# A change to a kernel

A Trainium2 kernel in Tile for eight cores. Each change is traced through the code before it is run; then its result is given, and at the end why.

## The inputs

From the reference program:

~~~python
D_MODEL = 1024
BATCH = 1
SEQ = 512
DEPTH = 2
GRID_W = 64
CTX_LEN = 256
EPS = 1e-6
F_FLOOR = 1e-20
N_MOD = 6
HG_WIDTH = 512
HG_HEADS = 4
HG_DIM = HG_WIDTH // HG_HEADS
CHUNK = 16
SC_WIDTH = 512
SC_HALF = SC_WIDTH // 2
CONV_W = 3
IN_COLS = 5 * HG_WIDTH + 3 * SC_WIDTH
SPLITS = tuple(HG_WIDTH * i for i in range(1, 6)) + (5 * HG_WIDTH + SC_WIDTH, 5 * HG_WIDTH + 2 * SC_WIDTH)
PEER_HEADS = 8
PEER_QDIM = 256
PEER_HALF = PEER_QDIM // 2
N_KEYS = 128
N_EXPERTS = N_KEYS * N_KEYS
PEER_TOPK = 16
PEER_BLOCK = 128
kernel_name = 'hybrid_hgrn2_shortconv_peer_dit'
_drawn_inputs = setup_float32
def setup_float32(seed: int = 0) -> dict:
    key = jax.random.key(0)
    ks = jax.random.split(key, 17)
    nrm = lambda k, shape, scale: jax.random.normal(k, shape, jnp.float32) * scale
    mix_w = HG_WIDTH + SC_WIDTH
    return {
        'x': nrm(ks[0], (BATCH, SEQ, D_MODEL), 1.0),
        'c': nrm(ks[1], (BATCH, D_MODEL), 1.0),
        'ctx': nrm(ks[2], (BATCH, CTX_LEN, D_MODEL), 1.0),
        'c_ctx': nrm(ks[3], (D_MODEL,), 1.0),
        'w_mod': nrm(ks[4], (DEPTH, D_MODEL, N_MOD * D_MODEL), 0.5 * D_MODEL ** -0.5),
        'b_mod': nrm(ks[5], (DEPTH, N_MOD * D_MODEL), 0.01),
        'norm1_g': 1.0 + nrm(ks[6], (DEPTH, D_MODEL), 0.1),
        'norm2_g': 1.0 + nrm(ks[7], (DEPTH, D_MODEL), 0.1),
        'w_in': nrm(ks[8], (DEPTH, D_MODEL, IN_COLS), D_MODEL ** -0.5),
        'conv_w': nrm(ks[9], (DEPTH, CONV_W, SC_WIDTH), CONV_W ** -0.5),
        'w_out': nrm(ks[10], (DEPTH, mix_w, D_MODEL), mix_w ** -0.5),
        'lb_logits': nrm(ks[11], (DEPTH, 2, HG_WIDTH), 0.5),
        'peer_wq': nrm(ks[12], (DEPTH, D_MODEL, PEER_HEADS * PEER_QDIM), D_MODEL ** -0.5),
        'peer_subkeys': nrm(ks[13], (DEPTH, PEER_HEADS, 2, N_KEYS, PEER_HALF), PEER_HALF ** -0.5),
        'peer_u': nrm(ks[14], (DEPTH, N_EXPERTS, D_MODEL), D_MODEL ** -0.5),
        'peer_v': nrm(ks[15], (DEPTH, N_EXPERTS, D_MODEL), PEER_HEADS ** -0.5),
        'final_g': 1.0 + nrm(ks[16], (D_MODEL,), 0.1),
    }
def setup_float32(seed=0):
    import zlib
    import numpy as np
    out = dict(_drawn_inputs(seed))
    spreads = {}
    factors = {'ctx': 32.958, 'c_ctx': 21.648}
    for name, (base, spread) in spreads.items():
        noise = np.random.default_rng([zlib.crc32(name.encode()), seed]).standard_normal(out[name].shape)
        drawn = base * np.exp(spread * noise) if base else spread * noise
        out[name] = __import__('jax').numpy.asarray(drawn.astype(out[name].dtype))
    for name, factor in factors.items():
        out[name] = (out[name] * factor).astype(out[name].dtype)
    return out
def setup_inputs():
    return {k: jnp.asarray(v).astype(jnp.bfloat16) for k, v in setup_float32(0).items()}
~~~

## The kernel

This version passes the check below. Parts that the changes do not touch are left out, as marked.

~~~python
import numpy as np
from concourse import mybir
import concourse.bass as bass
BF = mybir.dt.bfloat16
F32 = mybir.dt.float32
I32 = mybir.dt.int32
A = mybir.AluOpType
AF = mybir.ActivationFunctionType
AX = mybir.AxisListType
ET = mybir.EngineType
RG = [list(range(8))]
EPS = 1e-6
# ... lines 13 to 28 left out
def body(tc, ins, outs):
    nc = tc.nc
    V, S, G, T = nc.vector, nc.scalar, nc.gpsimd, nc.tensor
    dma = nc.sync.dma_start
    pid = nc.sync.partition_id()
    def ag(o, i, pat="R p f -> S p R f"):
        with tc.collective(replica_groups=RG, shared_outs=[o], sems=1) as cc:
            (r,) = cc.sems
            inc = cc.remote_dma_broadcast_einops(o, i, remote_sem=r, repeat=pat)
            cc.wait_inc(r, inc, acquire=[o])
    def a2a(o, i, pat="R p S f -> S p R f"):
        with tc.collective(replica_groups=RG, shared_outs=[o], sems=1) as cc:
            (r,) = cc.sems
            inc = cc.remote_dma_broadcast_einops(o, i, remote_sem=r, rearrange=pat)
            cc.wait_inc(r, inc, acquire=[o])
    def rs(o, i, pat="R p S f -> S p f"):
        with tc.collective(replica_groups=RG, shared_outs=[o], shared_ins=[i], sems=1) as cc:
            (r,) = cc.sems
            inc = cc.remote_dma_broadcast_einops(o, i, remote_sem=r, reduce=pat, op=A.add)
            cc.wait_inc(r, inc, acquire=[o], acquire_for_writing=[i])
    def bc(ap, dim, shape):
        return ap.unsqueeze(dim).broadcast_to(shape)
# ... lines 51 to 62 left out
    c_mat = nc.inline_tensor(
        np.stack([np.eye(128), np.eye(128)[::-1], np.full((128, 128), 1 / 1024.0), np.full((128, 128), 1 / 128.0)], 1)
        .astype(np.float32), name="c_mat")
    c_ik = nc.inline_tensor(np.broadcast_to(np.arange(128, dtype=np.float32)[None, :], (128, 128)).copy(), name="c_ik")
    c_i = nc.inline_tensor(np.broadcast_to(np.arange(128, dtype=np.int32)[None, :], (128, 128)).copy(), name="c_i")
    pos = np.arange(NC_)
    c_pi = nc.inline_tensor(np.broadcast_to(pos.astype(np.int32)[None], (128, NC_)).copy(), name="c_pi")
    c_pf = nc.inline_tensor(
        np.broadcast_to(np.stack([(NC_ - pos) * 16384.0, (NC_ - pos) * 2.0])[None], (128, 2, NC_)).astype(np.float32).copy(),
        name="c_pf")
    with tc.sbuf_pool(name="pers", bufs=1) as P, tc.psum_pool(name="psa", bufs=3) as PA, tc.psum_pool(name="psb", bufs=5) as PB:
# ... lines 74 to 77 left out
        xT = P.tile([128, 8, 96], F32, name="xT")
        hx = P.tile([128, 8, 64], BF, name="hx")
        hc = P.tile([128, 8, 32], BF, name="hc")
        hq = P.tile([128, 8, 96], BF, name="hq")
        HXs = [P.tile([128, 8, 4, 64], BF, name=f"HX{i}") for i in range(2)]
        HC = P.tile([128, 8, 8, 32], BF, name="HC")
        MA = P.tile([128, 16, 2], F32, name="MA")
        MB = P.tile([128, 8, 20], F32, name="MB")
# ... lines 86 to 107 left out
        WV = P.tile([128, 8, 128], BF, name="WV")
        WC = P.tile([128, 8, 128], BF, name="WC")
        WG = P.tile([128, 8, 512], BF, name="WG")
        WO = P.tile([128, 8, 1024], BF, name="WO")
        epsT = P.tile([128, 1], F32, name="epsT")
        V.memset(epsT[:], EPS)
        scr = P.tile([1, 64], F32, name="scr")
        ngate = [0]
        ident, J, on1024, on128 = mat[:, 0, :], mat[:, 1, :], mat[:, 2, :], mat[:, 3, :]
        wq = R1[:].rearrange("p (k c) -> p k c", k=8)
        VV = RV[:].rearrange("p (j d) -> p j d", j=16)
        def mod(l, g, c):
            t, i = (MD1, g) if l else ((MA, g) if g < 2 else (MD0, g - 2))
            return t[:, 8 * i:8 * i + 8, c]
# ... lines 122 to 137 left out
        def load_w2(l):
            dma(out=WO[:], in_=ins["w_out"][l].rearrange("(k p) d -> p k d", p=128))
        uns = {}
        def load_un(l, j):
            un = P.tile([128, 1024], BF, name="un", tag="un", bufs=3)
# ... lines 143 to 146 left out
        def load_q(l, qs):
            wv_ = ins["peer_wq"][l].rearrange("(k p) c -> p k c", p=128)
            for q in qs:
                dma(out=wq[:, :, 512 * q:512 * q + 512], in_=wv_[:, :, 512 * q:512 * q + 512])
# ... lines 151 to 153 left out
        def sumsq(a, b, halves=False):
            sq = P.tile([128, 8, 96], BF, name="sq", tag="sq", bufs=1)
            p = psB([128, 96])
            for (k0, k1) in ([(0, 4), (4, 8)] if halves else [(0, 8)]):
                S.activation(sq[:, k0:k1, a:b], xT[:, k0:k1, a:b], AF.Square)
                for k in range(k0, k1):
                    T.matmul(p[:, a:b], lhsT=on1024, rhs=sq[:, k, a:b], start=k == 0, stop=k == 7)
            return p
        def pow_rstd(dst, src):
            S.activation(dst, src, AF.Ln, bias=epsT[:])
            S.activation(dst, dst, AF.Exp, scale=-0.5)
        def warm(rhs, n):
            p = psB([128, 512])
            for _ in range(n):
                T.matmul(p[:], lhsT=ident, rhs=rhs, start=True, stop=True)
        def table(name):
            S.preload_act_table_set(name)
        def gate(ap):
            i = ngate[0]
            ngate[0] += 1
            dma(out=scr[0:1, i:i + 1].bitcast(ap.dtype) if ap.dtype != BF else scr[0:1, i:i + 1].bitcast(BF)[:, 0:1], in_=ap)
        SEGX, SEGC = (0, 64, 0), (64, 96, 1)
        def squares(a, b):
            sq = P.tile([128, 8, 96], BF, name="sq", tag="sq", bufs=1)
            for k0 in (0, 4):
                S.activation(sq[:, k0:k0 + 4, a:b], xT[:, k0:k0 + 4, a:b], AF.Square)
# ... lines 180 to 185 left out
        def norm_seg(l, gs, seg, after, post=None, split=False):
            norm_b(norm_a(l, gs, seg), after, post, split)
        def norm_a(l, gs, seg):
            a, b, c = seg
            sq = squares(a, b)
            xa = P.tile([128, 8, 64], F32, name="xa", tag="xa", bufs=1)
            V.tensor_tensor(out=xa[:, :, 0:b - a], in0=xT[:, :, a:b], in1=bc(mod(l, gs, c), 2, [128, 8, b - a]), op=A.mult)
            return l, gs, seg, sq, xa
        def norm_b(args, after, post=None, split=False):
            l, gs, (a, b, c), sq, xa = args
            n = b - a
            p = meansq(sq, a, b)
            rt = P.tile([128, 96], F32, name="rt", tag="rt", bufs=1)
            pow_rstd(rt[:, a:b], p[:, a:b])
            if post is not None:
                post()
            d = hc if c else hx
            for E_, k0, k1 in ([(V, 0, 4), (G, 6, 8), (V, 4, 6)] if split else [(V, 0, 4), (V, 4, 8)]):
                E_.tensor_tensor(out=xa[:, k0:k1, 0:n], in0=xa[:, k0:k1, 0:n], in1=bc(rt[:, a:b], 1, [128, k1 - k0, n]), op=A.mult)
                E_.tensor_tensor(out=d[:, k0:k1], in0=xa[:, k0:k1, 0:n], in1=bc(mod(l, gs - 1, c)[:, k0:k1], 2, [128, k1 - k0, n]), op=A.add)
            after()
        def norm2(l, gs, fill):
            rt = P.tile([128, 96], F32, name="rt", tag="rt", bufs=1)
            xa = P.tile([128, 8, 64], F32, name="xa", tag="xa", bufs=1)
            xac = P.tile([128, 8, 32], F32, name="xac", tag="xac", bufs=1)
            p = sumsq(0, 96, True)
            V.tensor_tensor(out=xa[:], in0=xT[:, :, 0:64], in1=bc(mod(l, gs, 0), 2, [128, 8, 64]), op=A.mult)
            G.tensor_tensor(out=xac[:], in0=xT[:, :, 64:96], in1=bc(mod(l, gs, 1), 2, [128, 8, 32]), op=A.mult)
            pow_rstd(rt[:], p[:])
            fill()
            G.tensor_tensor(out=xac[:], in0=xac[:], in1=bc(rt[:, 64:96], 1, [128, 8, 32]), op=A.mult)
            V.tensor_tensor(out=xa[:], in0=xa[:], in1=bc(rt[:, 0:64], 1, [128, 8, 64]), op=A.mult)
            V.tensor_tensor(out=hq[:, :, 0:64], in0=xa[:], in1=bc(mod(l, gs - 1, 0), 2, [128, 8, 64]), op=A.add)
            G.tensor_tensor(out=hq[:, :, 64:96], in0=xac[:], in1=bc(mod(l, gs - 1, 1), 2, [128, 8, 32]), op=A.add)
            S.activation(hx[:], hq[:, :, 0:64], AF.Copy)
            S.activation(hc[:], hq[:, :, 64:96], AF.Copy)
# ... lines 222 to 224 left out
        def ag_x(with_c=False):
            parts = [(HXs[i][:], hx[:, 4 * i:4 * i + 4, :]) for i in range(2)]
            if with_c:
                parts.append((HC[:], hc[:]))
            with tc.collective(replica_groups=RG, shared_outs=[o for o, _ in parts], sems=len(parts)) as cc:
                sems = cc.sems
                incs = [cc.remote_dma_broadcast_einops(o.rearrange("p r k t -> p r (k t)"), i.rearrange("p k t -> p (k t)"),
# ... lines 232 to 239 stand in the diff
            S.dma_start(out=xin[64:96], in_=ins["ctx"][0])
            table("sigmoid_and_others")
            cnd = R.tile([128, 2, 8], BF, name="cnd")
            rowsA = R.tile([18, 128], BF, name="rowsA")
            rowsB = R.tile([42, 128], BF, name="rowsB")
            V.memset(rowsB[:], 0.0)
            matf = R.tile([128, 4, 128], F32, name="matf")
            G.dma_start(out=matf[:], in_=c_mat[:])
# ... lines 248 to 255 left out
            G.dma_start(out=rowsA[2:18], in_=ins["norm1_g"].rearrange("l (k p) -> (l k) p", p=128))
# ... lines 257 to 259 left out
            dma(out=hvt[64:128].unsqueeze(1), in_=c_hv[bass.ds(pid, 1)].rearrange("o c t -> c o t"))
            ikf = P.tile([128, 128], F32, name="ikf")
            def bulk1():
                gate(MA[0:1, 0:1, 0])
                load_wb(0)
                dma(out=mask[:], in_=c_mask[:])
                gate(HXs[1][0:1, 0, 0, 0:1])
                dma(out=wmB0, in_=wms[0][:, :, bass.ds(pid * 512 + 2048, 512)])
                dma(out=wmB1, in_=wms[1][:, :, bass.ds(pid * 768, 768)])
                load_wc(0)
                dma(out=ikf[:], in_=c_ik[:])
# ... lines 271 to 279 stand in the diff
                G.dma_start(out=rowsB[34:36, 64 * d:64 * d + 64], in_=ins["lb_logits"][:, d, :])
            G.dma_start(out=rowsB[36:42, 64:128], in_=ins["conv_w"].rearrange("l t c -> (l t) c"))
            V.tensor_copy(mat[:], matf[:])
            sg = R.tile([128, 2, 8], F32, name="sg")
            S.activation(sg[:], cnd[:], AF.Sigmoid)
            table("natural_log_exp_and_others")
# ... lines 286 to 290 left out
            V.tensor_copy(xT[:], pt[:])
# ... lines 292 to 299 left out
            msA = R.tile([128, 4], F32, name="msA")
            V.tensor_tensor(out=msA[:].rearrange("p (g c) -> p g c", c=2), in0=pm[:], in1=bc(ng[:, 0:2], 2, [128, 2, 2]), op=A.add)
            rt0 = R.tile([128, 96], F32, name="rt0")
            xa0 = R.tile([128, 8, 96], F32, name="xa0")
            pow_rstd(rt0[:], pss[:])
            table("sigmoid_and_others")
            for (a, b, c) in (SEGX, SEGC):
                V.tensor_tensor(out=xa0[:, :, a:b], in0=xT[:, :, a:b], in1=bc(rt0[:, a:b], 1, [128, 8, b - a]), op=A.mult)
            ag(MA[:].rearrange("p (r j) c -> p r (j c)", r=8), msA[:])
            V.tensor_scalar(out=MA[:, 8:16, :], in0=MA[:, 8:16, :], scalar1=1.0, scalar2=None, op0=A.add)
            V.tensor_tensor(out=MA[:, 8:16, :], in0=MA[:, 8:16, :], in1=bc(ng[:, 2:10], 2, [128, 8, 2]), op=A.mult)
            for (a, b, c), d, fn in ((SEGX, hx, ag_x), (SEGC, hc, ag_c)):
                for E_, k0, k1 in ([(V, 0, 8)] if c else [(V, 0, 4), (G, 6, 8), (V, 4, 6)]):
                    E_.tensor_tensor(out=xa0[:, k0:k1, a:b], in0=xa0[:, k0:k1, a:b], in1=bc(mod(0, 1, c)[:, k0:k1], 2, [128, k1 - k0, b - a]), op=A.mult)
                    E_.tensor_tensor(out=d[:, k0:k1], in0=xa0[:, k0:k1, a:b], in1=bc(mod(0, 0, c)[:, k0:k1], 2, [128, k1 - k0, b - a]), op=A.add)
                fn()
                S.activation(hq[:, :, a:b], d[:], AF.Copy)
            bulk1()
# ... lines 318 to 324 stand in the diff
            V.tensor_tensor(out=lbd[:], in0=ng[:, 53:54], in1=ng[:, 52:53], op=A.subtract)
            S.activation(lb[:, 0:1], lbd[:], AF.Sigmoid)
# ... lines 327 to 332 left out
            def taps(l):
                G.tensor_tensor(out=dg[64:128, l], in0=bc(ident[64:128, 64:128], 1, [64, 9, 64]), in1=bc(cw[64:128, l], 2, [64, 9, 64]), op=A.mult)
# ... lines 335 to 342 left out
                    for k in range(8):
                        T.matmul(pm[:, i, :], lhsT=w[:, k, :], rhs=csP[:, k, :], start=k == 0, stop=k == 7)
# ... lines 345 to 351 stand in the diff
                for t, i, n in ((MD0, 2, 28), (MD1, 1, 10), (MD1, 4, 36)):
                    m_ = t[:, 8 * i:8 * i + 8, :]
                    G.tensor_scalar(out=m_, in0=m_, scalar1=1.0, scalar2=None, op0=A.add)
                    G.tensor_tensor(out=m_, in0=m_, in1=bc(ng[:, n:n + 8], 2, [128, 8, 2]), op=A.mult)
# ... lines 356 to 361 left out
        def sk_ev():
            for q, pk in skp:
                S.activation(skT[:].rearrange("q h (a n) -> q n (h a)", n=16)[:, 8 * q:8 * q + 8, :], pk[:], AF.Copy)
            skp.clear()
        def mixer(l, X, ctx_path):
            full = l == 0
            nl = 96 if full else 64
            xr_ = HXk
            cr_ = lambda k: HC[:, :, k, :]
            def projx(W, m, k0=0, k1=8, p=None):
                if p is None:
                    p = psA([128, 8, 64])
                for k in range(k0, k1):
                    T.matmul(p[0:m], lhsT=W[:, k, 0:m], rhs=xr_(k), start=k == 0, stop=k == 7)
                return p[:].rearrange("p r t -> p (r t)") if k1 == 8 else p
# ... lines 377 to 382 left out
            kf = X.tile([128, 768], F32, name="kf") if not full else None
# ... lines 384 to 392 left out
            m = 1
            while m < 128:
# ... lines 395 to 406 stand in the diff
            og = X.tile([128, 4, nl], F32, name="og")
            osq = X.tile([128, 4, nl], BF, name="osq")
            orc = X.tile([128, 4, nl], BF, name="orc")
            ro = X.tile([128, 4 * nl], F32, name="ro")
            gps = []
            def gate_mm(h):
                if h == 0:
                    gps.append(psA([128, 4, 96]))
                pg = gps[0]
                for k in range(8):
# ... lines 417 to 428 stand in the diff
                zgate_b(a, b)
            def zgate_a(p, a, b):
                sl = slice(b - 1, a - 1 if a else None, -1)
                kd = KS if full else kf
# ... lines 433 to 436 left out
            def zgate_b(a, b):
                if full:
                    V.tensor_scalar(out=f[:, a:b], in0=f[:, a:b], scalar1=1e-20, scalar2=None, op0=A.max)
                else:
                    V.tensor_scalar(out=f[:, a:b], in0=f[:, a:b], scalar1=lb[:, 1:2], scalar2=lb[:, 0:1], op0=A.mult, op1=A.add)
                    V.tensor_scalar(out=f[:, a:b], in0=f[:, a:b], scalar1=1e-20, scalar2=None, op0=A.max)
                    V.tensor_scalar(out=KS[:, a:b], in0=kf[:, a:b], scalar1=lb[:, 1:2], scalar2=None, op0=A.mult)
            def qev(p, a, b):
                sl = slice(b - 1, a - 1 if a else None, -1)
                if full:
                    V.tensor_copy(Q0[0:64, a:b], p[0:64])
                else:
                    S.activation(Q0[0:64, a:b], p[0:64], AF.Copy)
                if full and a:
                    V.tensor_copy(Q0[64:128, sl], p[0:64])
                else:
                    S.activation(Q0[64:128, sl], p[0:64], AF.Copy)
# ... lines 454 to 456 left out
            qev(qx, 256, 768)
            S.activation(cg[64:128, 0:512], qx[64:128], AF.Copy)
# ... lines 459 to 466 stand in the diff
            def vcp():
                S.activation(vT[:, 0:256], projc(WV, 128), AF.Copy)
            def qmul(g):
                if full and g == GX:
                    return
                a, b = 128 * g[0], 128 * g[1]
                (G if g == GC else V).tensor_tensor(out=QP[:, a:b], in0=Q0[:, a:b], in1=f[:, a:b], op=A.mult)
            def upd(g, m, q=True, E_=None):
                E_ = E_ or (G if g == GC else V)
# ... lines 476 to 479 left out
                E_.tensor_tensor(out=kv[:, :, 0, :], in0=kv[:, :, 0, :], in1=bc(tv[:, :, 1], 2, [128, n, m]), op=A.mult)
                if q:
                    qv = QP[:, a:b].rearrange("p (n w m) -> p n w m", w=2, m=m)
                    E_.tensor_tensor(out=qv[:, :, 1, :], in0=qv[:, :, 1, :], in1=bc(tv[:, :, 0], 2, [128, n, m]), op=A.mult)
                E_.tensor_tensor(out=tots[m][:, a // (2 * m):b // (2 * m)], in0=tv[:, :, 0], in1=tv[:, :, 1], op=A.mult)
            def lev_mm(g, m):
# ... lines 486 to 489 left out
                for d in range(2):
                    dk = slice(64 * d, 64 * d + 64)
# ... lines 492 to 510 left out
            def lev_cp(g, m, pds):
                a, b = g
                nt = b - a
                for d, pd in enumerate(pds):
                    if m <= 16:
                        li = 0 if m == 0 else m.bit_length()
                        V.copy_predicated(out=AD[:, d, a:b, :], mask=bc(mask[:, li, :], 1, [128, nt, 32]), data=pd[:])
                    elif m == 32:
                        for b2 in range(2):
                            S.activation(AT[64 * b2:64 * b2 + 32, d, a:b, 64 * b2 + 32:64 * b2 + 64], pd[64 * b2:64 * b2 + 32], AF.Copy)
                    else:
                        S.activation(AT[0:64, d, a:b, 64:128], pd[0:64], AF.Copy)
                if m == 16:
                    late.append(g)
                elif m == 32 and not full:
                    for (a, b) in late:
                        ad_copies(G.tensor_copy, a, b)
# ... lines 528 to 530 left out
            def vals_t(g):
                pvt = psB([128, 4, 128], BF)
                for n, p in enumerate(range(*g)):
                    T.transpose(pvt[:, n, :], vT[:, 128 * p:128 * p + 128], ident)
                S.activation(v[:, g[0]:g[1], :], pvt[:, 0:g[1] - g[0], :], AF.Copy)
            def vals_r(g):
                prx = psB([128, 4, 128])
                T.matmul(prx[:, 0:g[1] - g[0]], lhsT=J, rhs=v[:, g[0]:g[1], :], start=True, stop=True)
                S.activation(vr[:, g[0]:g[1], :], prx[:, 0:g[1] - g[0]], AF.Copy)
            hvs = {}
            def cx_ev(cx):
                hvs[0] = cx
            def cut_proj(W, m, ev, n=4):
# ... lines 544 to 548 left out
                        st_[0] = p
                    else:
                        ev(p)
# ... lines 552 to 563 stand in the diff
                pg_ = pc[:].rearrange("p (r w) -> p r w", w=64)
                D = lambda i: dg[64:128, l, i, :]
                T.matmul(pc[:], lhsT=D(1), rhs=u[64:128, 0:512], start=True, stop=False)
                T.matmul(pg_[:, :, 1:64], lhsT=D(3), rhs=ug[:, :, 0:63], start=False, stop=False)
                hvs[2] = pc
            def conv2x_b():
                pc = hvs[2]
# ... lines 571 to 573 left out
                T.matmul(pg_[:, :, 0:63], lhsT=D(5), rhs=ug[:, :, 1:64], start=False, stop=False)
                T.matmul(pc[:, 64:512], lhsT=D(6), rhs=u[64:128, 0:448], start=False, stop=False)
                T.matmul(pc[:, 0:448], lhsT=D(8), rhs=u[64:128, 64:512], start=False, stop=True)
# ... lines 577 to 583 stand in the diff
                T.matmul(pc[:], lhsT=D(1), rhs=u[64:128, 512:768], start=True, stop=False)
                T.matmul(pc[:, 1:256], lhsT=D(0), rhs=u[64:128, 512:767], start=False, stop=False)
                T.matmul(pc[:, 0:255], lhsT=D(2), rhs=u[64:128, 513:768], start=False, stop=True)
                hvs[3] = pc
# ... lines 588 to 594 stand in the diff
                pd = lev_mm(g, m)
                pend.append((g, m, pd))
            def flush(keep):
                while len(pend) > keep:
                    lev_cp(*pend.pop(0))
            def chain(groups, items, per, slots=None, last={}):
                bud = [0.0]
                def slot():
                    if slots is not None:
                        for fn in slots.pop(0):
# ... lines 605 to 640 left out
                while m < 128:
                    for g in groups:
# ... lines 643 to 648 left out
                        else:
                            kt_ev(list(range(*g))[:3 if g == GX else 2], 0 if g == GX else 1)
# ... lines 651 to 656 left out
                assert not slots
            def ocv_mul():
                ocvx()
# ... lines 660 to 671 stand in the diff
                for n, p in enumerate(ps_):
                    T.transpose(pk[:, n, :], KS[:, 128 * p:128 * p + 128], ident)
                if gi:
                    V.tensor_copy(KT[:, ps_[0]:ps_[-1] + 1, :], pk[:, 0:len(ps_), :])
                else:
                    S.activation(KT[:, ps_[0]:ps_[-1] + 1, :], pk[:, 0:len(ps_), :], AF.Copy)
# ... lines 678 to 684 left out
            def states(plc, plx):
                tot = tots[64]
                for p in range(5):
# ... lines 688 to 690 left out
                    else:
                        V.scalar_tensor_tensor(out=ST[:, p, :], in0=ST[:, p - 1, :], scalar=tot[:, p:p + 1], in1=pl, op0=A.mult, op1=A.add)
                    S.activation(SF[0:64, p + 1, :], ST[0:64, p, :], AF.Copy)
                    S.activation(SB[64:128, p + 1, :], ST[64:128, p, :], AF.Copy)
# ... lines 695 to 707 left out
            if full:
# ... lines 709 to 711 left out
                qev(qc, 0, 256)
                S.activation(cg[64:128, 512:768], qc[64:128], AF.Copy)
# ... lines 714 to 725 stand in the diff
                def zcp():
                    zgate_a(projc(WZ, 128), 0, 256)
                def zcd():
                    V.tensor_scalar(out=f[:, 0:256], in0=f[:, 0:256], scalar1=lb[:, 1:2], scalar2=lb[:, 0:1], op0=A.mult, op1=A.add)
                    V.tensor_scalar(out=f[:, 0:256], in0=f[:, 0:256], scalar1=1e-20, scalar2=None, op0=A.max)
                    for p in range(2):
                        fr = f[:, 128 * p + 127:(128 * p - 1 if p else None):-1]
                        V.tensor_tensor_scan(WS[:, p, 127::-1], fr, zs[:], 1.0, A.mult, A.add)
# ... lines 734 to 737 left out
                zs = X.tile([128, 128], F32, name="zs")
                G.memset(WS[:], 1.0)
# ... lines 740 to 748 stand in the diff
                kt_ev([0, 1], 1)
                po = psA([128, 4, 128])
                for i in range(4):
                    outs_a(i, 2, 4, po)
            if full:
# ... lines 754 to 764 left out
            if not full:
                for h in range(4):
                    gate_mm(h)
                gate_ev()
            if full:
                for i in range(2):
                    outs_b(i, 0, 2, pc_)
                S.activation(osb[:, :, 64:96], pc_[:].rearrange("p i (h t) -> p (i h) t", h=4), AF.Copy)
            for i in range(4):
                outs_b(i, 2, 4, po)
            S.activation(osb[:, 0:4, 0:64], po[:, 0:2].rearrange("p i (h t) -> p (i h) t", h=2), AF.Copy)
            V.tensor_copy(osb[:, 4:8, 0:64], po[:, 2:4].rearrange("p i (h t) -> p (i h) t", h=2))
            a2a(opr[:], osb[:])
            cvv = cvr[:].rearrange("p (q w) t -> p q w t", w=2)
# ... lines 779 to 791 stand in the diff
                load_q(0, (2,))
                for j in range(3):
                    load_un(0, j)
                load_q(0, (1, 3))
            else:
                gate(opr[0:1, 0, 0:1])
                load_q(1, (3,))
            for dt in range(8):
                for k in range(4):
                    T.matmul(py[dt // 4][:, dt % 4, 0:nl], lhsT=WO[:, 4 + k, 128 * dt:128 * dt + 128], rhs=cv2[:, k, :], start=k == 0 and dt % 4 == 0, stop=False)
            warm(WO[:, 0, 0:512], 3 if full else 1)
            ov = opr[:].rearrange("p (h w) t -> p h w t", w=2)
            V.tensor_tensor(out=osum[:], in0=ov[:, :, 0, :], in1=ov[:, :, 1, :], op=A.add)
# ... lines 805 to 812 stand in the diff
            sk_t(l, 0)
            sk_t(l, 1)
            sk_ev()
            warm(WO[:, 0, 0:512], 2)
            V.tensor_tensor(out=orc[:], in0=og[:], in1=ro3, op=A.mult)
            for dt in range(8):
                for k in range(4):
                    T.matmul(py[dt // 4][:, dt % 4, 0:nl], lhsT=WO[:, k, 128 * dt:128 * dt + 128], rhs=orc[:, k, :], start=False, stop=k == 3 and dt % 4 == 3)
            for hf in range(2):
                t = X.tile([128, 4, nl], F32, name="gt", tag=f"gt{hf}")
                for a, b, c in ((SEGX, SEGC) if full else (SEGX,)):
                    V.tensor_tensor(out=t[:, :, a:b], in0=py[hf][:, :, a:b], in1=bc(mod(l, 2, c)[:, 4 * hf:4 * hf + 4], 2, [128, 4, b - a]), op=A.mult)
                V.tensor_tensor(out=xT[:, 4 * hf:4 * hf + 4, 0:nl], in0=xT[:, 4 * hf:4 * hf + 4, 0:nl], in1=t[:], op=A.add)
            pre = lambda: (u_t(l, 0), u_t(l, 1))
            if full:
# ... lines 828 to 832 left out
            warm(WO[:, 0, 0:512], 3)
        uTs = {}
        def u_t(l, j):
# ... lines 836 to 839 left out
            uT = P.tile([128, 8, 128], BF, name="uT", tag="uT", bufs=3)
            if j % 3 == 2:
                V.tensor_copy(uT[:], pu[:])
            else:
                S.activation(uT[:], pu[:], AF.Copy)
# ... lines 845 to 850 left out
        def u_release(l):
            gate(HXs[1][0:1, 0, 0, 0:1])
# ... lines 853 to 855 left out
        def u_loads(l, j):
# ... lines 857 to 860 left out
            elif l == 0 and j in (3, 7, 9, 11):
                {3: load_wa, 7: load_wb, 9: load_wc, 11: load_w2}[j](1)
        def peer(l, X, hook, last=None):
            full = l == 0
            NT = 96 if full else 64
            nhp = 12 if full else 8
# ... lines 867 to 869 left out
            for n, q in enumerate((0, 2, 1, 3)):
                pq = psA([128, 4, 96])
                for i in range(4):
                    for k in range(8):
                        T.matmul(pq[:, i, 0:NT], lhsT=wq[:, k, 512 * q + 128 * i:512 * q + 128 * i + 128], rhs=(hq[:, k, :] if full else hx[:, k, :]), start=k == 0, stop=k == 7)
# ... lines 875 to 1005 left out
            def batch(c, s):
# ... lines 1007 to 1016 left out
                def later():
# ... lines 1018 to 1021 left out
                    for w in range(CT // 4):
                        pg = psB([128, 4, 128])
                        for i in range(4):
                            t = 4 * w + i
                            T.matmul(pg[:, i, :], lhsT=e2[:, :, t], rhs=e1[:, :, t], start=True, stop=True)
                        q0 = CT * s + 4 * w
                        o = gs_[:, :, :, q0:q0 + 4].rearrange("p s i t -> p t (s i)")
                        S.activation(o, pg[:], AF.Copy)
                    if s == nb_[c] - 1:
                        if c:
                            mults(c - 1)
                        gr = X.tile([128, 8, 16, 32], BF, name="GR", tag="GR", bufs=1)
                        gr = gr[:].rearrange("p s i t -> p (s i t)")[:, 0:128 * n].rearrange("p (s i t) -> p s i t", s=8, i=16)
                        a2a(gr.rearrange("p r i t -> p r (i t)"), gs_.rearrange("p s i t -> p s (i t)"))
# ... lines 1036 to 1056 left out
            def u_m(j):
# ... lines 1058 to 1062 left out
                if full:
                    pz = psA([128, 8, 32])
                    for k in range(8):
                        T.matmul(pz[:], lhsT=uT[:, k, :], rhs=HC[:, :, k, :], start=k == 0, stop=k == 7)
                    S.activation(act[:, j, :, 64:96], pz[:], AF.Gelu)
            ustep = 3.6 if full else 2.7
# ... lines 1069 to 1081 left out
            table("natural_log_exp_and_others")
            yrs = {}
            def send(c, ys):
                n = chunks[c][1] - chunks[c][0]
                if c == 2 and last is not None:
                    yr = P.tile([128, 8, 32], BF, name="YR", tag="YR", bufs=2)
                    yrs[c] = yr[:].rearrange("p d t -> p (d t)")[:, 0:8 * n].rearrange("p (d t) -> p d t", d=8)
                    last(yrs[c].rearrange("p d t -> p (d t)"), ys.rearrange("p s d t -> p s (d t)"))
                    return
                yr = P.tile([128, 8, 32], BF, name="YR", tag="YR", bufs=2)
# ... lines 1092 to 1103 stand in the diff
                    return
                done.add(c)
                a, b = chunks[c]
# ... lines 1107 to 1110 left out
            pumps = {(0, 0): 3, (0, 1): 3, (0, 2): 0, (0, 3): 3} if full else {(0, 0): 3}
            pump(3)
            for c, (a, b) in enumerate(chunks):
                n = b - a
                mults(c)
                ys = X.tile([128, 8, 8, 32], BF, name="YS", tag="YS", bufs=2)
                ys = ys[:].rearrange("p s d t -> p (s d t)")[:, 0:64 * n].rearrange("p (s d t) -> p s d t", s=8, d=8)
                for d2 in range(4):
                    py = psA([128, 2, 8, n])
                    for dd in range(2):
                        dt = 2 * d2 + dd
                        for j in range(16):
                            T.matmul(py[:, dd], lhsT=VV[:, j, 128 * dt:128 * dt + 128], rhs=act[:, j, :, a:b], start=j == 0, stop=j == 15)
                    if d2 == 1 and (c == 1 or c and full):
                        finish(c - 1)
                        hook(c, 0)
                    S.activation(ys[:, :, 2 * d2:2 * d2 + 2, :].rearrange("p s d t -> p d s t"), py[:], AF.Copy)
                    if d2 == 2 and c < 2:
                        if ("r", c + 1) not in GSs:
# ... lines 1130 to 1146 stand in the diff
            def hook0(c, i):
                if c == 1 and i == 0:
                    load_next()
                if c == 2 and i == 0:
                    nrm[1] = norm_a(1, 1, SEGX)
# ... lines 1152 to 1178 stand in the diff
            mixer(1, X, (ctx_a, ctx_b))
        FIN = [(0, 32, 0), (32, 56, 32), (56, 64, 64)]
        def final_a(h):
            a, b, _ = FIN[h]
            sq = squares(a, b)
            xa = P.tile([128, 8, 64], F32, name="xa", tag="xa", bufs=1)[:, :, 0:b - a]
            V.tensor_tensor(out=xa, in0=xT[:, :, a:b], in1=bc(ng[:, 44:52], 2, [128, 8, b - a]), op=A.mult)
            return sq, xa
        def final_b(h, X, sq, xa):
            a, b, _ = FIN[h]
            p = meansq(sq, a, b)
            rt = X.tile([128, 32], F32, name=f"rtf{h}")
            pow_rstd(rt[:, 0:b - a], p[:, a:b])
            ob = X.tile([128, 8, 32], BF, name=f"ob{h}")
            return lambda: (V.tensor_tensor(out=ob[:, :, 0:b - a], in0=xa, in1=bc(rt[:, 0:b - a], 1, [128, 8, b - a]), op=A.mult), ob)[1]
        def final_c(h, ob):
            a, b, q0 = FIN[h]
            q = slice(q0, q0 + b - a)
            pts = []
            for k0 in (0, 4):
                pt = psB([96, 4, 128], BF)
                for k in range(4):
                    T.transpose(pt[q, k, :], ob[:, k0 + k, 0:b - a], ident)
                pts.append(pt)
            return pts
        def final_d(h, pts):
            a, b, q0 = FIN[h]
            q = slice(q0, q0 + b - a)
# ... lines 1207 to 1215 left out
        def last_send(o, i):
            with tc.collective(replica_groups=RG, shared_outs=[WO[0:32], o], shared_ins=[i], sems=2) as cc:
                s1, s2 = cc.sems
                i1 = cc.remote_dma_broadcast_einops(WO[0:32], ot0, remote_sem=s1, repeat="R p f -> S p R f")
                i2 = cc.remote_dma_broadcast_einops(o, i, remote_sem=s2, reduce="R p S f -> S p f", op=A.add)
                cc.wait_inc(s2, i2, acquire=[o], acquire_for_writing=[i])
                cc.wait_inc(s1, i1, acquire=[WO[0:32]])
            out_dma(0)
        with tc.sbuf_pool(name="fin", bufs=1, reuse_waits="tile") as F, tc.sbuf_pool(name="peer1", bufs=1, reuse_waits="tile") as X:
# ... lines 1225 to 1234 left out
            warm(busy, 4)
# ... lines 1236 to 1238 left out
            warm(busy, 4)
            finish1(2)
            ob2 = final_b(2, F, *final_a(2))
            warm(busy, 2)
# ... lines 1243 to 1248 left out
~~~

## The check

Each version is built for the chip and then run in the instruction-level simulator with its race detector on. The run must end, and the outputs must be finite and agree with the reference within bounds. A version can fail by a data race, a semaphore race, a deadlock, NaN or inf, wrong values, a read of memory that it has not written, or a refusal by the build. The simulator fills memory that was never written with NaN and refuses most reads of bytes that still belong to an earlier tile. Tile gives a tile its slot at its first write; tiles of one tag take their slots in the order in which the code first writes them, while other ready work may be reordered; a deadlock over slots is found when the kernel is built.

## Change 1, to the kernel above

~~~diff
--- before.py
+++ after.py
@@ -232,8 +232,13 @@
                                                        remote_sem=sm, repeat="R p f -> S p R f") for sm, (o, i) in zip(sems, parts)]
                 for sm, inc, (o, _) in zip(sems, incs, parts):
                     cc.wait_inc(sm, inc, acquire=[o])
-        def ag_c():
-            ag(HC[:].rearrange("p r k t -> p r (k t)"), hc[:].rearrange("p k t -> p (k t)"))
+        def ag_c(mid=lambda: None):
+            o, i = HC[:].rearrange("p r k t -> p r (k t)"), hc[:].rearrange("p k t -> p (k t)")
+            with tc.collective(replica_groups=RG, shared_outs=[o], sems=1) as cc:
+                (r,) = cc.sems
+                inc = cc.remote_dma_broadcast_einops(o, i, remote_sem=r, repeat="R p f -> S p R f")
+                mid()
+                cc.wait_inc(r, inc, acquire=[o])
         with tc.sbuf_pool(name="pro", bufs=1) as R:
             xin = R.tile([96, 1024], BF, name="xin")
             S.dma_start(out=xin[0:64], in_=ins["x"][0])
@@ -271,9 +276,8 @@
                 dma(out=pi[:], in_=c_pi[:])
                 dma(out=pf[:], in_=c_pf[:])
                 dma(out=ii[:], in_=c_i[:])
+                load_w2(0)
                 load_sk(0)
-                load_q(0, (0,))
-                load_w2(0)
             G.dma_start(out=rowsB[10:26], in_=ins["norm2_g"].rearrange("l (k p) -> (l k) p", p=128))
             G.dma_start(out=rowsB[26:34], in_=ins["final_g"].rearrange("(k p) -> k p", p=128))
             for d in range(2):
@@ -318,7 +322,7 @@
             prw2 = psB([128, 42], BF)
             T.transpose(prw2[:], rowsB[:], ident[0:42, 0:42])
             V.tensor_copy(ng[:, 18:60], prw2[:])
-            warm(hx[:].rearrange("p k t -> p (k t)"), 9)
+            warm(hx[:].rearrange("p k t -> p (k t)"), 6)
             for t in (AD, AT, SF, SB):
                 V.memset(t[:], 0.0)
             lbd = P.tile([128, 1], F32, name="lbd")
@@ -345,7 +349,7 @@
             def mods_ag():
                 msB = P.tile([128, 20], F32, name="msB")
                 V.tensor_tensor(out=msB[:].rearrange("p (g c) -> p g c", c=2), in0=mb[0][:], in1=bc(ng[:, 18:28], 2, [128, 10, 2]), op=A.add)
-                ag(MB[:], msB[:])
+                return msB
             def mods_b2():
                 G.tensor_copy(MD0[:].rearrange("p (r j) c -> p r (j c)", r=8), MB[:, :, 0:8])
                 G.tensor_copy(MD1[:].rearrange("p (r j) c -> p r (j c)", r=8), MB[:, :, 8:20])
@@ -395,12 +399,13 @@
                 tots[m] = X.tile([128, 768 // (2 * m)], F32, name=f"tot{m}")
                 m *= 2
             cg = X.tile([128, 768], F32, name="cg")
-            bg = X.tile([64, 768], F32, name="bg")
+            bg = X.tile([128, 768], F32, name="bg")
             u = X.tile([128, 768], BF, name="u")
             ocv = X.tile([64, 8, nl], BF, name="ocv")
             cvr = X.tile([64, 8, nl], BF, name="cvr")
             cv2 = X.tile([128, 4, nl], BF, name="cv2")
             gs = X.tile([128, 4, nl], F32, name="gs")
+            gl = X.tile([128, 4, nl], F32, name="gl") if full else None
             osb = X.tile([128, 8, nl], F32, name="osb")
             opr = X.tile([128, 8, nl], F32, name="opr")
             osum = X.tile([128, 4, nl], F32, name="osum")
@@ -417,12 +422,12 @@
                     T.matmul(pg[:, h, 0:nl], lhsT=WG[:, k, 128 * h:128 * h + 128], rhs=(hq[:, k, :] if full else hx[:, k, :]), start=k == 0, stop=k == 7)
                 if h == 3 and full:
                     S.activation(gs[:], pg[:, :, 0:nl], AF.Exp, scale=-1.0)
+                    S.activation(gl[:], pg[:, :, 0:nl], AF.Copy)
                     S.activation(gs[:], gs[:], AF.Copy, bias=1.0)
+                    G.tensor_tensor(out=gs[:], in0=gl[:], in1=gs[:], op=A.divide)
                 elif h == 3:
                     S.activation(gs[:], pg[:, :, 0:nl], AF.Sigmoid)
             def gate_ev():
-                if full:
-                    V.reciprocal(gs[:], gs[:])
                 V.tensor_tensor(out=gs[:], in0=gps[0][:, :, 0:nl], in1=gs[:], op=A.mult)
             def zgate(p, a, b):
                 zgate_a(p, a, b)
@@ -459,8 +464,8 @@
             if full:
                 V.tensor_tensor(out=QP[:, 256:768], in0=Q0[:, 256:768], in1=f[:, 256:768], op=A.mult)
             else:
+                table("natural_log_exp_and_others")
                 ctx_path[0]()
-                table("natural_log_exp_and_others")
             GX, GC = (2, 6), (0, 2)
             def vx_ev(p):
                 S.activation(vT[:, 256:768], p, AF.Copy)
@@ -552,12 +557,16 @@
                 return [(1.7 / n, lambda i=i: piece(i)) for i in range(n)]
             def ux():
                 V.tensor_tensor(out=u[64:128, 0:512], in0=hvs[0][64:128], in1=cg[64:128, 0:512], op=A.mult)
-                S.activation(bg[:, 0:512], hvs[0][0:64], AF.Copy)
+                S.activation(bg[0:64, 0:512], hvs[0][0:64], AF.Copy)
+            def ux_a():
+                S.activation(bg[:, 0:512], hvs[0], AF.Copy)
+            def ux_b():
+                G.tensor_tensor(out=u[64:128, 0:512], in0=bg[64:128, 0:512], in1=cg[64:128, 0:512], op=A.mult)
             def conv1c():
                 hvs[1] = projc(WC, 128)
             def uc():
                 V.tensor_tensor(out=u[64:128, 512:768], in0=hvs[1][64:128], in1=cg[64:128, 512:768], op=A.mult)
-                S.activation(bg[:, 512:768], hvs[1][0:64], AF.Copy)
+                S.activation(bg[0:64, 512:768], hvs[1][0:64], AF.Copy)
             def conv2x_a():
                 pc = psA([64, 512])
                 ug = u[64:128, 0:512].rearrange("p (r w) -> p r w", w=64)
@@ -577,7 +586,7 @@
             def ocvx():
                 pc = hvs[2]
                 V.tensor_tensor(out=ocv[:, :, 0:64], in0=pc[:].rearrange("p (r t) -> p r t", t=64),
-                                in1=bg[:, 0:512].rearrange("p (r t) -> p r t", t=64), op=A.mult)
+                                in1=bg[0:64, 0:512].rearrange("p (r t) -> p r t", t=64), op=A.mult)
             def conv2c():
                 pc = psA([64, 256])
                 D = lambda i: dg[64:128, l, i, :]
@@ -588,7 +597,7 @@
             def ocvc():
                 pc = hvs[3]
                 V.tensor_tensor(out=ocv[:, :, 64:96], in0=pc[:].rearrange("p (r t) -> p r t", t=32),
-                                in1=bg[:, 512:768].rearrange("p (r t) -> p r t", t=32), op=A.mult)
+                                in1=bg[0:64, 512:768].rearrange("p (r t) -> p r t", t=32), op=A.mult)
             pend = []
             late = []
             def step(g, m, nxt):
@@ -660,12 +669,18 @@
                 if full:
                     ocvc()
             def ocv_send():
-                a2a(cvr[:], ocv[:])
                 if full:
-                    mods_ag()
+                    msB = mods_ag()
+                    with tc.collective(replica_groups=RG, shared_outs=[cvr[:], MB[:]], sems=2) as cc:
+                        s1, s2 = cc.sems
+                        i1 = cc.remote_dma_broadcast_einops(cvr[:], ocv[:], remote_sem=s1, rearrange="R p S f -> S p R f")
+                        i2 = cc.remote_dma_broadcast_einops(MB[:], msB[:], remote_sem=s2, repeat="R p f -> S p R f")
+                        cc.wait_inc(s1, i1, acquire=[cvr[:]])
+                        cc.wait_inc(s2, i2, acquire=[MB[:]])
                 else:
-                    gate(cvr[0:1, 0, 0:1])
-                    load_q(1, (1,))
+                    a2a(cvr[:], ocv[:])
+                gate(cvr[0:1, 0, 0:1])
+                load_q(l, (0 if full else 1,))
             def kt_ev(ps_, gi):
                 ps_ = list(ps_)
                 pk = psB([128, 4, 128], BF)
@@ -714,12 +729,13 @@
                 table("natural_log_exp_and_others")
                 wv_ = cut_proj(WV, 128, vx_ev)
                 items = cut_proj(WC, 128, cx_ev) + wv_ + [(0, ux), (0.85, conv1c), (0.3, lambda: vals_t(GX)), (0.85, vcp), (0, uc), (0.3, lambda: vals_r(GX))] \
-                    + [(0.5, conv2x_a), (0.15, lambda: vals_t(GC)), (0.7, conv2x_b), (0.2, lambda: vals_r(GC)), (0.4, conv2c), (0, ocv_mul)] \
+                    + [(0.5, conv2x_a), (0.15, lambda: vals_t(GC)), (0.7, conv2x_b), (0.2, lambda: vals_r(GC)), (0.4, conv2c)] \
                     + [(0.5, lambda h=h: mods_b(h)) for h in range(3)]
                 def last_x():
                     mods_b(3)
                     ad_copies(lambda o, i: S.activation(o, i, AF.Copy), *GC)
                     ad_copies(V.tensor_copy, *GX)
+                    ocv_mul()
                 chain([GX, GC], items, 0.65, last={GX: last_x, GC: lambda: mods_b(4)})
                 ocv_send()
             else:
@@ -740,9 +756,11 @@
                 G.memset(zs[:], 0.0)
                 ctx_b = ctx_path[1]
                 cx, vv = [fn for _, fn in cut_proj(WC, 128, cx_ev)], [fn for _, fn in cut_proj(WV, 128, vx_ev)]
-                slots = [cx[0:2], cx[2:3], [cx[3], ctx_b], [vv[0], ux], vv[1:3], [vv[3], conv2x_a], [conv2x_b, lambda: vals_t(GX)],
-                         [ocv_mul, ocv_send, zcp, lambda: vals_r(GX)], [vcp], [lambda: vals_t(GC)]]
+                slots = [cx[0:2], cx[2:3], [cx[3], lambda: ctx_b(ux_a, ux_b)], [vv[0]], vv[1:3], [vv[3], conv2x_a], [conv2x_b, lambda: vals_t(GX)],
+                         [zcp, lambda: vals_r(GX)], [vcp], [lambda: vals_t(GC)]]
                 chain([GX], None, 0, slots)
+                ocv_mul()
+                ocv_send()
                 zcd()
                 plx = loc_mm([2, 3, 4])
                 vals_r(GC)
@@ -779,13 +797,13 @@
             V.tensor_copy(cv2[64:128], cvv[:, :, 1, :])
             S.activation(cv2[0:64], cvv[:, :, 0, :], AF.Copy)
             if full:
+                mods_b2()
                 for h in range(4):
                     gate_mm(h)
             else:
                 table("natural_log_exp_and_others")
             py = [psA([128, 4, 96]) for _ in range(2)]
             if full:
-                mods_b2()
                 taps(1)
                 G.tensor_copy(ik[:], bc(ikf[:], 2, [128, 128, CT]))
                 gate(opr[0:1, 0, 0:1])
@@ -805,8 +823,6 @@
             V.tensor_tensor(out=osq[:], in0=osum[:], in1=osum[:], op=A.mult)
             pn = psB([128, 4, 96])
             T.matmul(pn[:, :, 0:nl], lhsT=on128, rhs=osq[:], start=True, stop=True)
-            if full:
-                gate_ev()
             V.tensor_tensor(out=og[:], in0=osum[:], in1=gs[:], op=A.mult)
             ro3 = ro[:].rearrange("p (h t) -> p h t", h=4)
             pow_rstd(ro3, pn[:, :, 0:nl])
@@ -1092,12 +1108,17 @@
                 yr = yr[:].rearrange("p d t -> p (d t)")[:, 0:8 * n].rearrange("p (d t) -> p d t", d=8)
                 rs(yr.rearrange("p d t -> p (d t)"), ys.rearrange("p s d t -> p s (d t)"))
                 yrs[c] = yr
-            def finish(c, V=V):
+            def finish(c, V=V, k0=0, k1=8):
                 a, b = chunks[c]
-                yr = yrs[c]
-                t = P.tile([128, 8, 32], F32, name="yt", tag="yt", bufs=1)[:, :, 0:b - a]
-                V.tensor_tensor(out=t, in0=yr, in1=bc(mod(l, 5, 1 if a >= 64 else 0), 2, [128, 8, b - a]), op=A.mult)
-                V.tensor_tensor(out=xT[:, :, a:b], in0=xT[:, :, a:b], in1=t, op=A.add)
+                yr = yrs[c][:, k0:k1]
+                t = P.tile([128, 8, 32], F32, name="yt", tag="yt", bufs=1)[:, k0:k1, 0:b - a]
+                V.tensor_tensor(out=t, in0=yr, in1=bc(mod(l, 5, 1 if a >= 64 else 0)[:, k0:k1], 2, [128, k1 - k0, b - a]), op=A.mult)
+                V.tensor_tensor(out=xT[:, k0:k1, a:b], in0=xT[:, k0:k1, a:b], in1=t, op=A.add)
+            def send_half(h, ys):
+                k = slice(4 * h, 4 * h + 4)
+                if h == 0:
+                    yrs[2] = P.tile([128, 8, 32], BF, name="YR", tag="YR", bufs=2)
+                rs(yrs[2][:, k].rearrange("p d t -> p (d t)"), ys[:, :, k, :].rearrange("p s d t -> p s (d t)"))
             done = set()
             def mults(c):
                 if c in done:
@@ -1130,17 +1151,28 @@
                             pump(0)
                         mults(c + 1)
                     pump(pumps.get((c, d2), 0))
+                    if full and c == 2 and d2 == 2:
+                        send_half(0, ys)
+                        finish(2, G, 0, 4)
+                        hook(c, 9)
                     if full and c == 2 and d2 == 1:
                         hook(c, 1)
                     elif d2 >= 2 and (c == 1 or c and full):
                         hook(c, d2 - 1)
-                send(c, ys)
+                if full and c == 2:
+                    send_half(1, ys)
+                else:
+                    send(c, ys)
             return finish
         def load_next():
             load_sk(1)
             for j in range(3):
                 load_un(1, j)
         nrm = {}
+        def ctx_0(k0, k1):
+            if k0 == 0:
+                nrm[0] = P.tile([128, 8, 32], F32, name="xac", tag="xac", bufs=1)
+            G.tensor_tensor(out=nrm[0][:, k0:k1], in0=xT[:, k0:k1, 64:96], in1=bc(mod(1, 1, 1)[:, k0:k1], 2, [128, k1 - k0, 32]), op=A.mult)
         with tc.sbuf_pool(name="mix0", bufs=1, reuse_waits="tile") as X:
             mixer(0, X, None)
         with tc.sbuf_pool(name="peer0", bufs=1, reuse_waits="tile") as X:
@@ -1152,27 +1184,30 @@
                 if c == 2 and i == 1 and 1 in nrm:
                     norm_b(nrm.pop(1), ag_x)
                     table("sigmoid_and_others")
+                if i == 9:
+                    ctx_0(0, 4)
             finish0 = peer(0, X, hook0)
         def ctx_a():
-            finish0(2, G)
+            finish0(2, G, 4, 8)
             sq = P.tile([128, 8, 96], BF, name="sq", tag="sq", bufs=1)
             S.activation(sq[:, :, 64:96], xT[:, :, 64:96], AF.Square)
-            xa = P.tile([128, 8, 32], F32, name="xac", tag="xac", bufs=1)
-            G.tensor_tensor(out=xa[:], in0=xT[:, :, 64:96], in1=bc(mod(1, 1, 1), 2, [128, 8, 32]), op=A.mult)
+            ctx_0(4, 8)
+            xa = nrm[0]
             nrm[0] = sq, xa
-            gate(xa[0:1, 0, 0:1])
+            gate(xa[0:1, 4, 0:1])
             load_q(1, (0,))
-        def ctx_b():
+        def ctx_b(early, mid):
             sq, xa = nrm[0]
             p = psB([128, 32])
             for k in range(8):
                 T.matmul(p[:], lhsT=on1024, rhs=sq[:, k, 64:96], start=k == 0, stop=k == 7)
             rt = P.tile([128, 96], F32, name="rt", tag="rt", bufs=1)
             pow_rstd(rt[:, 64:96], p[:])
+            early()
             table("sigmoid_and_others")
             G.tensor_tensor(out=xa[:], in0=xa[:], in1=bc(rt[:, 64:96], 1, [128, 8, 32]), op=A.mult)
             G.tensor_tensor(out=hc[:], in0=xa[:], in1=bc(mod(1, 0, 1), 2, [128, 8, 32]), op=A.add)
-            ag_c()
+            ag_c(mid)
             gate(HC[0:1, 0, 0, 0:1])
             load_q(1, (2,))
         with tc.sbuf_pool(name="mix1", bufs=1, reuse_waits="tile") as X:
~~~

### Trace

1. Hunks, in order:
   - `ag_c(mid)`: inlines `ag` and calls `mid()` between the send and the wait (HC, hc, one semaphore).
   - `bulk1`: drops `load_q(0, (0,))`; `load_w2(0)` now comes before `load_sk(0)`.
   - `warm`: 9 becomes 6.
   - `mods_ag`: returns msB and no longer sends it.
   - `bg`: 64 to 128 partitions. `gl`: new, [128,4,96] F32, layer 0 only.
   - Gate: `gl` copy and a GpSimd divide; `gate_ev` loses the reciprocal.
   - Layer 1 table preload now precedes `ctx_path[0]()`.
   - `ux_a`/`ux_b` are new, and bg reads are sliced to 0:64.
   - `ocv_send`: layer 0 gets one collective with two semaphores; both layers gate on cvr and then load a q block.
   - Layer 0 `ocv_mul` moves to `last_x`; layer 1 `ocv_mul` and `ocv_send` move after the chain.
   - `mods_b2` moves before `gate_mm`; the layer 0 `gate_ev` call is removed.
   - `finish` takes k0, k1; `send_half` is new; `ctx_0`, hook 9, the `ctx_a` body and the `ctx_b` signature change.

2. `ag_c`. The prologue calls `fn()` with no argument, so `mid` does nothing and the body equals `ag`. In layer 1 `mid` is `ux_b`: it reads bg[64:128, 0:512] and cg[64:128, 0:512] and writes u[64:128, 0:512]. None of these is HC or hc. It adds no increment to `r`, so the wait still counts one transfer. How the builder treats an ordinary instruction inside that block is not printed.

3. Is the data of `ux_b` there? Slot 2 of layer 1 is `[cx[3], lambda: ctx_b(ux_a, ux_b)]`. `cx[3]` ends the projection through `ev(p)` = `cx_ev`, which sets hvs[0]. `early()` then runs `S.activation(bg[:, 0:512], hvs[0], AF.Copy)`, with hvs[0] a [128,512] view. So bg rows 64..127 are written before `mid`, and `cg[64:128, 0:512]` was copied from qx earlier. GpSimd has no PSUM access, and both operands of `ux_b` are SBUF, starting at partition 64. `conv2x_a` comes three slots later and reads u. Legal and ordered.

4. Does dropping `ux` from slot 3 change the count for `assert not slots`? Old list: 10 entries. New list: cx0:2, cx2:3, [cx3,ctx_b], [vv0], vv1:3, [vv3,conv2x_a], [conv2x_b,vals_t], [zcp,vals_r], [vcp], [vals_t] = 10. Equal.

5. `load_q`. `(0 if full else 1,)` parses as `((0 if full else 1),)`: (0,) for layer 0, (1,) for layer 1. Layer 0 q blocks: 0 in `ocv_send`, then 2, then 1 and 3. Layer 1: 0 in `ctx_a`, 2 in `ctx_b`, 1 in `ocv_send`, 3 after opr. All four are loaded before the `peer` loop `for n, q in enumerate((0, 2, 1, 3))`. `gate(cvr[0:1, 0, 0:1])` uses the BF branch. One more of the 64 scr columns is used; the full count of gates is in left-out lines.

6. Gate arithmetic, layer 0. At h == 3: gs = exp(-g); gl = g; gs = gs + 1; gs = gl / gs, which is g·sigmoid(g). The old path was 1/(1+exp(-g)) times g from PSUM. With both `V.reciprocal` and the `gate_ev` call gone for full, g is applied exactly once, and `og = osum * gs` follows. Is the divide reading PSUM? No: gl and gs are SBUF, as GpSimd requires. Whether GpSimd's tensor_tensor accepts divide the Trainium skill does not say. If exp overflowed, g/inf would be 0 as before. Layer 1 still uses Sigmoid and then `gate_ev` on PSUM times SBUF, one PSUM input.

7. PSUM slots. With `py` two tiles plus `gps[0]` there are three in psa; the gate tile's last reader is now the `gl` copy, earlier than before.

8. Layer 0 `ocv_mul` in `last_x`: hvs[2] and hvs[3] now hold two psa slots through mods_b(0..3). Would a third and a fourth be wanted? Projections cx, wv, conv1c and vcp are evacuated before. If the mods accumulator is in psa, the sum is 3 of 3. The pools used by `mods_b` and `lev_mm` stand in left-out lines, so a fourth cannot be shown. Is hvs[3] set by then? `conv2c` sits before mods_b(0..2) in items, and `last_x` continues with mods_b(3), consistent with items drained; the slot code is left out.

9. Layer 1: hvs[2] is held past zcp and vcp, each one psa tile evacuated at once, before `po`. At most 2 or 3. `ocv_send` after the chain keeps the collective order ag_c, a2a(cvr), a2a(opr) on every core alike.

10. Collective in `ocv_send`: s1 counts only cvr, s2 only MB, each with its own increment, and each wait acquires its own output. msB [128,20] into MB [128,8,20] has the shape `ag` used. mods_b(4), last of GC, precedes `ocv_send`, so mb is complete. MB is read by `mods_b2` after the s2 wait, and `mod(0, 2, c)`, which reads MD0, comes later still.

11. Tables. `ctx_a` runs only Square after the preload; `ctx_b` runs Ln and Exp in `pow_rstd`, `early` is a Copy, then sigmoid is loaded before zcp. Square already ran beside Ln/Exp in the norms.

12. `send_half(0, ys)` at c == 2, d2 == 2: d2 = 0 and 1 wrote dt 0..3, and d2 = 2 wrote dt 4,5. k = 0:4, so every byte sent is written. Input [128,8,4·32] = [128,8,128], output [128,128], pattern "R p S f -> S p f". Chunk 2 is (64,96), n = 32, matching the unreshaped YR tile. At d2 = 3 ScalarE writes ys dt 6,7, disjoint from the bytes peers still read. `send_half(1)` after the loop sends 4:8, all written. Each `rs` has its own semaphore.

13. YR has bufs=2: chunk 0 slot, chunk 1 slot, chunk 2 reuses chunk 0's. finish(0) ran at c = 1, d2 = 1, so the slot is free. `yrs[2][:, 0:4]` works on the tile and on APs. `finish(2, G, 0, 4)` reads YR 0:4 while half 1 lands in 4:8: disjoint.

14. yt bufs=1: each call takes a fresh tile, writes [:, k0:k1] and reads just that. xT chunk 2 gets halves 0:4 (peer) and 4:8 (`ctx_a`), each added once; the final `finish1(2)` uses the defaults 0:8.

15. xac: hook 9 calls `ctx_0(0, 4)`, which makes the tile after xT[:, 0:4] is updated; `ctx_a` calls `ctx_0(4, 8)` after the second finish. Does any other xac tile come between? norm2(0) is earlier. `nrm[0]` is the tile, then becomes (sq, xa). The gate reads xa[0:1, 4, 0:1], written by the second half. `hook(2, 1)` fired again at d2 == 2 finds 1 popped from nrm and does nothing.

16. Could G wait for ever? On G, `finish(2, G, 0, 4)` waits for the half 0 sum, whose senders need only ys 0:4 from all cores, sent earlier on each. Half 1 follows. No cycle.

17. Weighing: no printed line gives a fault. Space grows by 1,536 bytes per partition, for gl; bg keeps its bytes per partition. The riskiest new access is the split reduce into YR beside G's reads and ScalarE's ys writes; it closes with `k = slice(4 * h, 4 * h + 4)`, which keeps the halves disjoint. The remaining doubt lies in the GpSimd divide and in psa occupancy in unseen lines. The forecast is that the version passes.

Verdict before the run: it passes the check (chance of passing: 82 in 100).

### Result

The version was refused by the build.

~~~text
AssertionError: tensor_tensor on nc.gpsimd: divide with in0 dt.float32, in1 dt.float32 and out dt.float32 has no Pool-engine datapath: with a floating-point out the Pool engine runs only pow, or add, subtract and mult on floating-point inputs (neuron-cc: NCC_IBIR766 "the Pool engine only supports pow/add/subtract/mult for float TensorTensor", or NCC_IXCG966 / NCC_IXCG083 when in0 is a 32- or 64-bit integer); use nc.vector.tensor_tensor
~~~

## Trying a fix

The message refuses a `tensor_tensor` on `nc.gpsimd` with `divide` and float32 for in0, in1 and out; for a floating-point out it allows there only pow, or add, subtract and mult on floating-point inputs. The one printed line of that kind is `G.tensor_tensor(out=gs[:], in0=gl[:], in1=gs[:], op=A.divide)` in `gate_mm`, added by the change; `gl` and `gs` are both F32. Steps 6 and 17 left this operator as a doubt. A repair has to give g / (1 + exp(-g)) without that operator on GpSimd. `V.reciprocal(gs[:], gs[:])`, which the kernel ran before the change, followed by a GpSimd `mult` with `gl` does so. This pair keeps the final product on GpSimd. The other printed GpSimd `tensor_tensor` calls use mult or add.

~~~diff
--- before.py
+++ after.py
@@ -425,5 +425,6 @@
                     S.activation(gl[:], pg[:, :, 0:nl], AF.Copy)
                     S.activation(gs[:], gs[:], AF.Copy, bias=1.0)
-                    G.tensor_tensor(out=gs[:], in0=gl[:], in1=gs[:], op=A.divide)
+                    V.reciprocal(gs[:], gs[:])
+                    G.tensor_tensor(out=gs[:], in0=gl[:], in1=gs[:], op=A.mult)
                 elif h == 3:
                     S.activation(gs[:], pg[:, :, 0:nl], AF.Sigmoid)
~~~

Both operators have been built in this kernel on the same engines and dtype, and the operands lie in SBUF, so the refusal should go. The value is g times 1/(1+exp(-g)), as before the change, and no tile is added. What remains is a fault that the refusal hid: psa slots held by `hvs[2]` and `hvs[3]` until `last_x`, the instruction inside the `ag_c` block, or the split reduce. None shows in printed lines, so passing is more likely than not. Chance of passing: 77 in 100.

The patched version passed the check.

The run confirms that the refusal is gone and that none of the forecast's hidden faults stops this version in the simulator; it was not run on a chip. The patch cures the fault: the reciprocal goes back to an engine that ran it before the change, and the product stays on GpSimd. It gives up the part of the change that freed Vector of the layer 0 gate's reciprocal. No printed line shows another place to mend.

## Why change 1 failed

The rule that decides the case is the build's own: it judges the ALU operation of one GpSimd instruction together with its operand dtypes, so timing and data play no part. Before the change these lines were safe because the reciprocal and the product in `gate_ev` both ran on Vector, and the layer 0 gate gave GpSimd no arithmetic.

On a chip. The build refuses this version, so no program exists and nothing reaches a chip.

The trace in hindsight. Step 6 went wrong. It reached the exact line and asked whether the divide reads PSUM, but left open whether GpSimd accepts the operation. Step 17 then said that no printed line gives a fault, which is false of that line, and forecast a pass with the divide as a remaining doubt. Memory was checked, the operation was not. The code gave a warning: the printed GpSimd `tensor_tensor` calls in the kernel before the change use `A.mult` or `A.add`, and the old path used `V.reciprocal(gs[:], gs[:])`. The change therefore brought an operation to the engine that no printed line had used there.

Step 12's remark that peers still read bytes of `ys` has the right direction for a reduce. Step 16 spoke of half 0's senders; a `reduce=` broadcast is a pull, in which each receiver reads its slice from all eight sources. Its conclusion does not rest on that word. The doubts about `psa` in steps 8 and 17 came to nothing: the patched version keeps `ocv_mul` in `last_x` and builds without a deadlock.

To carry over. When a change moves float arithmetic to GpSimd, check the ALU operation together with the operand dtypes as well as the memory: a float32 `tensor_tensor` there may be pow, add, subtract or mult, and a divide is refused.
